# A change to a kernel

A Trainium2 kernel in raw Bass. Each change is traced through the code before it is run; then its result is given, and at the end why.

## The inputs

From the reference program:

~~~python
D_MODEL = 1024
BATCH = 1
SEQ = 1024
DEPTH = 1
DEC_BATCH = 1
DEC_SEQ = 64
PAST_LEN = 512
CHUNK = 64
HEAD_DIM = 64
A_HEADS = 8
A_KV = 2
IDX_HEADS = 4
IDX_DIM = 64
TOPK_MAX = 256
Q_BLOCK = 128
B_HEADS = 8
B_KV = 2
WINDOW = 128
W_CHUNKS = WINDOW // CHUNK
A_WIDTH = A_HEADS * HEAD_DIM
B_WIDTH = B_HEADS * HEAD_DIM
N_BUCKETS = 32
MAX_DISTANCE = 1024
EPS = 1e-6
NEG = -1e30
COL_NAMES = ('a_q', 'a_k', 'a_v', 'a_z', 'i_q', 'i_k', 'i_w', 'b_q', 'b_k', 'b_v', 'b_z', 'g_a', 'g_b')
COL_SIZES = (A_WIDTH, A_KV * HEAD_DIM, A_KV * HEAD_DIM, A_WIDTH, IDX_HEADS * IDX_DIM, IDX_DIM, IDX_HEADS,
             B_WIDTH, B_KV * HEAD_DIM, B_KV * HEAD_DIM, B_WIDTH, D_MODEL, D_MODEL)
IN_WIDTH = sum(COL_SIZES)
kernel_name = 'hybrid_dsa_swa_stream_step'
_drawn_inputs = setup_inputs
def setup_inputs(seed: int = 0) -> dict:
    key = jax.random.key(seed)
    ks = jax.random.split(key, 22)
    f32 = jnp.float32
    def nrm(k, shape, s=1.0):
        return s * jax.random.normal(k, shape, f32)
    wc = min(WINDOW, PAST_LEN)
    return {
        'x_prompt': nrm(ks[0], (BATCH, SEQ, D_MODEL)),
        'x_sample': nrm(ks[1], (DEC_BATCH, DEC_SEQ, D_MODEL)),
        'cache_a_k': nrm(ks[2], (DEPTH, DEC_BATCH, PAST_LEN, A_KV, HEAD_DIM)),
        'cache_a_v': nrm(ks[3], (DEPTH, DEC_BATCH, PAST_LEN, A_KV, HEAD_DIM)),
        'cache_a_ik': nrm(ks[4], (DEPTH, DEC_BATCH, PAST_LEN, IDX_DIM)),
        'cache_b_k': nrm(ks[5], (DEPTH, DEC_BATCH, wc, B_KV, HEAD_DIM)),
        'cache_b_v': nrm(ks[6], (DEPTH, DEC_BATCH, wc, B_KV, HEAD_DIM)),
        'c_prompt': nrm(ks[7], (BATCH, D_MODEL)),
        'c_sample': nrm(ks[8], (DEC_BATCH, D_MODEL)),
        'norm_g': 1.0 + nrm(ks[9], (DEPTH, D_MODEL), 0.05),
        'w_ada': nrm(ks[10], (DEPTH, D_MODEL, 3 * D_MODEL), 0.5 * D_MODEL ** -0.5),
        'b_ada': nrm(ks[11], (DEPTH, 3 * D_MODEL), 0.01),
        'w_in': nrm(ks[12], (DEPTH, D_MODEL, IN_WIDTH), D_MODEL ** -0.5),
        'a_q_norm': 1.0 + nrm(ks[13], (DEPTH, HEAD_DIM), 0.05),
        'a_k_norm': 1.0 + nrm(ks[14], (DEPTH, HEAD_DIM), 0.05),
        'b_q_norm': 1.0 + nrm(ks[15], (DEPTH, HEAD_DIM), 0.05),
        'b_k_norm': 1.0 + nrm(ks[16], (DEPTH, HEAD_DIM), 0.05),
        'b_sinks': nrm(ks[17], (DEPTH, B_HEADS)),
        'rel_bias': nrm(ks[18], (N_BUCKETS, A_HEADS + B_HEADS), 0.5),
        'w_oa': nrm(ks[19], (DEPTH, A_WIDTH, D_MODEL), A_WIDTH ** -0.5),
        'w_ob': nrm(ks[20], (DEPTH, B_WIDTH, D_MODEL), B_WIDTH ** -0.5),
        'w_out': nrm(ks[21], (DEPTH, D_MODEL, D_MODEL), D_MODEL ** -0.5),
    }
def setup_inputs(seed=0):
    import zlib
    import numpy as np
    out = dict(_drawn_inputs(seed))
    spreads = {}
    factors = {'cache_a_k': 5.068,
     'cache_a_v': 3.998,
     'cache_a_ik': 4.492,
     'b_ada': 4.099,
     'a_q_norm': 8.0,
     'b_q_norm': 43.38,
     'b_sinks': 64.0,
     'rel_bias': 6.302}
    for name, (base, spread) in spreads.items():
        noise = np.random.default_rng([zlib.crc32(name.encode()), seed]).standard_normal(out[name].shape)
        drawn = base * np.exp(spread * noise) if base else spread * noise
        out[name] = jnp.asarray(drawn.astype(out[name].dtype))
    for name, factor in factors.items():
        out[name] = (out[name] * factor).astype(out[name].dtype)
    return out
~~~

## The kernel

This version passes the check below. Parts that the changes do not touch are left out, as marked.

~~~python
import concourse.bass as bass
from concourse import mybir
from contextlib import ExitStack
F32 = mybir.dt.float32
F32R = mybir.dt.float32r
BF16 = mybir.dt.bfloat16
I32 = mybir.dt.int32
ALU = mybir.AluOpType
ACT = mybir.ActivationFunctionType
AX = mybir.AxisListType
D = 1024
KD = D // 128
SEQ, DEC, PAST, WIN = 1024, 64, 512, 128
TOK = SEQ + DEC
NT = SEQ // 128 + 1
SAMPLE = NT - 1
HD = 64
CHUNK = 64
IDX_W = 4 * HD + HD + 4
NAT_W = 1536
CW = 512
GROUPS = [(0, 384), (384, 384), (768, 320)]
NEG_BIG = 1e30
TAKEN = -3.0e38
KSEL, KSEL_S = 256, (PAST + DEC) // 4
BIAS_L = 1151
EPS = 1e-6
SBUF0 = 16512
def rows_of(t):
    return DEC if t == SAMPLE else 128
def keys_of(t):
    return PAST + DEC if t == SAMPLE else 128 * (t + 1)
def keys_b(t):
    return WIN + DEC if t == SAMPLE else (128 if t == 0 else 256)
def build_program(nc, t):
    ctx = ExitStack()
    with ctx:
        def at(name, shape, dt, offset):
            return nc.alloc_sbuf_tensor_at(name, shape, dt, offset=SBUF0 + offset)
        def sem(name):
            return ctx.enter_context(nc.semaphore(name))
        PS = ctx.enter_context(nc.psum_tensor("PS", [128, 8, 512], F32))
        def bank(b):
            return PS[:, b, :]
        HH = at("HH", [128, KD, TOK], F32R, 0)
        HL = at("HL", [128, KD, TOK], F32R, 34816)
        WB = 69632
        WH = [at(f"WH{i}", [128, KD, CW], F32R, WB + 32768 * i) for i in range(2)]
        WL = [at(f"WL{i}", [128, KD, CW], F32R, WB + 32768 * i + 16384) for i in range(2)]
        RAW = at("RAW", [128, 4, CW], F32, WB + 65536)
        XB = WB + 65536 + 8192
        XT = at("XT", [128, KD, TOK], F32, XB)
        IQT = at("IQT", [128, 4, TOK], F32R, XB)
        IKT = at("IKT", [128, 2, SEQ], F32R, XB + 17408)
        IKTS = at("IKTS", [128, 2, PAST + DEC], F32R, XB + 25600)
        STG = at("STG", [128, 3, CW], F32, XB)
        ZS = at("ZS", [128, 2, 384], F32, XB + 6144)
        ZC = at("ZC", [128, 2, 384], F32, XB + 9216)
        MASK = at("MASK", [128, 5184], BF16, XB + 24448)
        SCB = XB + 34816
        SC = at("SC", [128, 4800], F32, SCB)
        SM = SCB + 19200
        XNAT = [at(f"XN{i}", [128, D], F32, WB + 4096 * i) for i in range(8)] + \
               [at("XN8", [128, D], F32, 61440)]
        WADA = [at(f"WADA{k}", [128, 3 * D], F32, 12288 * k) for k in range(5)] + \
               [at(f"WADA{k}", [128, 3 * D], F32, WB + 32768 + 12288 * (k - 5)) for k in (5, 6)] + \
               [at("WADA7", [128, 3 * D], F32, SCB)]
        ONEH = at("ONEH", [32, BIAS_L], F32, WB + 32768 + 24576)
        BV = at("BV", [16, BIAS_L], F32, SCB + 12288)
        SQJ = at("SQJ", [128, D], F32, 65536)
        MROW = at("MROW", [2, 2 * D], F32, 61440)
        MROWG = at("MROWG", [2, D], F32, WB + 32768 + 24576)
        off = [SM]
        def small(name, shape, dt=F32, size=None):
            n = 1
            for s in shape[1:]:
                n *= s
            n *= 2 if dt == BF16 else 4
            h = at(name, shape, dt, off[0])
            off[0] += (n + 31) // 32 * 32
            return h
        IDF = small("IDF", [128, 128])
        IDR = small("IDR", [128, 128], F32R)
        IDB = small("IDB", [128, 128], BF16)
        GAM = small("GAM", [128, 4, HD])
        SINK = small("SINK", [128, 8])
        NSINK = small("NSINK", [128, 8])
        CS = small("CS", [128, KD, 2])
        CG = small("CG", [128, KD, 2])
        CSIL = small("CSIL", [128, KD, 2])
        NG = small("NG", [128, KD])
        BADA = small("BADA", [128, 24])
        RELB = small("RELB", [32, 16])
        MOD = small("MOD", [128, 24, 2])
        SCL = small("SCL", [128, KD, 2])
        SS = small("SS", [128, NT])
        RV = small("RV", [128, NT])
        RI = small("RI", [128, NT], I32)
        RT = small("RT", [128, NT])
        RY = small("RY", [128, NT])
        IW = small("IW", [128, NT, 4])
        GROW = small("GROW", [16, 128])
        M8 = small("M8", [128, 2, 8])
        NM = small("NM", [128, 2, 8])
        DEN = small("DEN", [128, 2, 8])
        ES = small("ES", [128, 2, 8])
        SD = small("SD", [128, 8])
        RDEN = small("RDEN", [128, 8])
        IN2 = [at(f"IN{i}", [128, 6, 2, HD], F32R, off[0] + 3072 * i) for i in range(2)]
        NIDX = at("NIDX", [128, 2, IDX_W], F32, off[0] + 6144)
        CIK = at("CIK", [128, 4, HD], F32, off[0] + 6144 + 2624)
        SSQ = at("SSQ", [128, NT * 20], F32, off[0] + 9792)
        RVQ = at("RVQ", [128, NT * 20], F32, off[0])
        RIQ = at("RIQ", [128, NT * 20], I32, off[0] + 768)
        RTQ = at("RTQ", [128, NT * 20], F32, off[0] + 1536)
        RYQ = at("RYQ", [128, NT * 20], F32, XB + 23552)
        assert SBUF0 + off[0] + 9792 + 720 <= 229344, off[0]
        BTA = at("BTA", [128, 8, 1024], F32, 0)
        BTB = at("BTB", [128, 8, 256], F32, 32768)
        KTA = at("KTA", [128, 2, 2, SEQ], F32R, 40960)
        KTAS = at("KTAS", [128, 2, 2, PAST + DEC], F32R, 57344)
        QKV = at("QKV", [128, 2, NAT_W], F32, WB)
        QS = at("QS", [128, 16, 2, HD], F32R, WB + 12288)
        KS = at("KS", [128, 4, 4, HD], F32R, WB + 20480)
        QT = [at("QT0", [128, 16, 128], F32R, WB + 24576), at("QT1", [128, 16, 128], F32R, WB + 65536)]
        KTB = at("KTB", [128, 2, 2, SEQ], F32R, 102400)
        KTBS = at("KTBS", [128, 2, 2, WIN + DEC], F32R, 118784)
        VA = at("VA", [128, 8, 128], F32, 121856)
        VAS = at("VAS", [128, 5, 128], F32, 125952)
        VB = at("VB", [128, 8, 128], F32, 128512)
        VBS = at("VBS", [128, 2, 128], F32, 132608)
        XNB = at("XNB", [128, 20, HD], F32, XB + 6144)
        XG = at("XG", [128, 20, HD], F32, XB + 12288)
        LG = [at("LG0", [128, 1024], F32, XB), at("LG1", [128, 1024], F32, XB + 17408)]
        ATTN = [at("ATTN0", [128, 512], F32, XB + 4096), at("ATTN1", [128, 512], F32, 66560)]
        PB = [at("PB0", [128, 1024], F32, SCB), at("PB1", [128, 1024], F32, SCB + 4096), at("PB2", [128, 1024], F32, off[0] + 4096)]
        ZT = at("ZT", [128, 4, 128], F32, XB + 21504)
        PT = at("PT", [128, 2, 1024], F32, SCB + 8192)
        KSC = at("KSC", [128, 2, 4, HD], F32R, SCB + 16384)
        ATS = at("ATS", [128, 2, 4, 128], F32, off[0])
        CK = at("CK", [128, 5, 128], F32, off[0] + 8192)
        ZH = at("ZH", [128, KD, TOK], F32R, 0)
        ZL = at("ZL", [128, KD, TOK], F32R, 34816)
        MH = at("MH", [128, KD, TOK], F32R, 69632)
        ML = at("ML", [128, KD, TOK], F32R, 104448)
        ZST = [at(f"ZST{g}", [128, KD, GROUPS[g][1]], F32, (WB, WB + 12288, 102400)[g]) for g in range(3)]
        WOH = [at("WOH0", [128, KD, 128], F32R, 135168), at("WOH1", [128, KD, 128], F32R, XB)]
        WOL = [at("WOL0", [128, KD, 128], F32R, 139264), at("WOL1", [128, KD, 128], F32R, XB + 4096)]
        ORAW = at("ORAW", [128, 2, KD, 128], F32, XB + 8192)
        GT = at("GT", [128, 3, 2, 384], F32, XB + 16384)
        TM = at("TM", [128, 2, 3, 384], F32, XB + 25600)
        GATE = at("GATE", [128, 2, D], F32, SCB)
        YW = 256
        NYC = D // YW
        UH = [at("UH0", [128, KD, YW], F32R, SCB + 8192)] + \
             [at(f"UH{i}", [128, KD, YW], F32R, 16384 * (i - 1)) for i in range(1, NYC)]
        UL = [at("UL0", [128, KD, YW], F32R, off[0])] + \
             [at(f"UL{i}", [128, KD, YW], F32R, 16384 * (i - 1) + 8192) for i in range(1, NYC)]
        UQ = [at("UQ0", [128, 2, YW], F32, SCB + 16384), at("UQ1", [128, 2, YW], F32, off[0] + 8192)]
        URAW = [at(f"URAW{i}", [128, KD, YW], F32, XB + 8192 * i) for i in range(2)]
        XR = at("XR", [128, 3, YW], F32, 57344)
        YT = at("YT", [128, 3, YW], F32, 57344 + 3072)
        YO = at("YO", [128, 3, YW], F32, 57344 + 6144)
        snat = nc.dram_tensor("snat", [TOK, NAT_W], F32).ap()
        gz = nc.dram_tensor("gz", [3 * D, TOK], F32).ap()
        attd = nc.dram_tensor("attd", [D, TOK], F32).ap()
        btad = nc.dram_tensor("btad", [128, 8, 1024], F32).ap()
        btbd = nc.dram_tensor("btbd", [128, 8, 256], F32).ap()
        bvd = nc.dram_tensor("bvd", [16, BIAS_L], F32).ap()
        gated = nc.dram_tensor("gated", [2 * KD, 128], F32).ap()
# ... lines 171 to 211 left out
        nat_copied = sem("nat_copied")
        z_pool = sem("z_pool")
        stg_out = [sem(f"stg_out{i}") for i in range(3)]
        kv_in = sem("kv_in")
        bta_in = sem("bta_in")
        zt_in = sem("zt_in")
        qkv_in = [sem(f"qkv_in{i}") for i in range(2)]
        rms_ready = sem("rms_ready")
# ... lines 220 to 232 left out
        tev_act = sem("tev_act")
# ... lines 234 to 259 left out
        SOFF = {}
        o = 0
        for tt in range(2, NT):
            SOFF[tt] = o
            o += keys_of(tt)
        MOFF = {}
        o = 0
        for tt in range(NT):
            MOFF[tt] = o
            o += keys_of(tt)
        def tcols(tt):
            return slice(128 * tt, 128 * tt + rows_of(tt))
        CHUNKS = [("idx", 0, IDX_W)]
# ... lines 273 to 275 left out
        NCH = len(CHUNKS)
        PIECES = []
# ... lines 278 to 282 left out
        NP = len(PIECES)
        PEND = [len([1 for c, _, _ in PIECES if c <= e]) for e in range(NCH)]
        ZP = [p for p, (c, j, w) in enumerate(PIECES) if w[0] == "z"]
        NST = [len([p for p in range(len(PIECES)) if p % 3 == i]) for i in range(3)]
        ITEMS = NT + PAST // 128
        SCORED = [tt for tt in range(2, NT)]
        SHEADS = [(tt, h) for tt in SCORED for h in range(4)]
        UNITS = [(tt, br, h) for tt in range(NT) for br in range(2) for h in range(8)]
        NU = len(UNITS)
        def unit_keys(u):
            tt, br, _ = UNITS[u]
            return keys_b(tt) if br else keys_of(tt)
        S0, S1 = -17, NU + 8
        TP = {s: [] for s in range(S0, S1)}
        for s in range(S0, S1):
            if 0 <= s - 2 < NU:
                for j in range((unit_keys(s - 2) + 511) // 512):
                    TP[s].append(("P", s - 2, j))
        for tt in range(NT):
            base = 16 * (tt - 1)
            for j in range(4):
                TP[base + 9 + j].append(("Q", tt, j))
            for j in range(2):
                TP[base + 13 + j].append(("K", tt, j))
        for i in range(5):
            TP[16 * (2 + i) + 6].append(("C", i, 0))
        for g in range(2 * NT):
            TP[8 * g + 13].append(("A", g // 2, g % 2))
        TQ = [(s, x) for s in range(S0, S1) for x in TP[s]]
        TIDX = {x: q for q, (_, x) in enumerate(TQ)}
        PREP0 = {16 * (tt - 1): tt for tt in range(NT)}
        CACHE_STEP = {16 * (2 + i) + 3: i for i in range(5)}
        def prep(s, after):
            return PREP0.get(s - after)
        def k_stores(tt):
            return tt + 1 + (tt >= SAMPLE - 1) + (tt >= SAMPLE)
        EV = []
        for q, (_, x) in enumerate(TQ):
            EV.append("V" if x[0] == "A" or sum(e == "V" for e in EV) <= sum(e == "S" for e in EV) else "S")
        def evacs(q):
            return EV[:q + 1].count("V"), EV[:q + 1].count("S")
        def wait_evacs(eng, q):
            v, a = evacs(q)
            if v:
                eng.wait_ge(tev_dve, v)
            if a:
                eng.wait_ge(tev_act, a)
        def wait_evac(eng, q):
            eng.wait_ge(tev_dve if EV[q] == "V" else tev_act, evacs(q)[EV[q] == "S"])
        def last_t(u):
            return TIDX[("P", u, (unit_keys(u) + 511) // 512 - 1)]
        def t_evac(eng, copy, x, done):
            q = TIDX[x]
            eng.wait_ge(tr_pe, q + 1)
            src = bank(4 + q % 2).rearrange("p (b n) -> p b n", b=4)
            if x[0] == "P":
                u, j = x[1], x[2]
                r, nk = rows_of(UNITS[u][0]), unit_keys(u) - 512 * j
                full, part = min(4, nk // 128), nk % 128 if nk < 512 else 0
                dst = PT[:, u % 2, 512 * j:512 * (j + 1)].rearrange("p (b n) -> p b n", b=4)
                if u >= 2:
                    eng.wait_ge(pv_pe, u - 1)
                if full:
                    last = copy(dst[:, 0:full, 0:r], src[:, 0:full, 0:r])
                if part:
                    last = copy(dst[0:part, full, 0:r], src[0:part, full, 0:r])
            elif x[0] == "Q":
                if x[1] >= 2:
                    eng.wait_ge(qk_pe, 16 * (x[1] - 1))
                r = rows_of(x[1])
                last = copy(QT[x[1] % 2][:, 4 * x[2]:4 * x[2] + 4, 0:r], src[:, :, 0:r])
            elif x[0] == "A":
                g, r = 2 * x[1] + x[2], rows_of(x[1])
                if g >= 2:
                    eng.wait_ge(att_out[g % 2], 16 * (g // 2))
                eng.wait_ge(zt_in, 16 * (g + 1))
                last = nc.vector.tensor_tensor(ATS[:, g % 2, :, 0:r], src[:, :, 0:r], ZT[:, :, 0:r], ALU.mult)
            else:
                if x[0] == "C":
                    dst = KTAS[:, :, :, 128 * x[1]:128 * (x[1] + 1)] if x[1] < 4 else KTBS[:, :, :, 0:WIN]
                elif x[1] == SAMPLE:
                    dst = KTBS[:, :, :, WIN:WIN + DEC] if x[2] else KTAS[:, :, :, PAST:PAST + DEC]
                else:
                    dst = (KTB if x[2] else KTA)[:, :, :, tcols(x[1])]
                r = rows_of(x[1]) if x[0] == "K" else 128
                last = copy(dst, bank(4 + q % 2).rearrange("p (a b n) -> p a b n", a=2, b=2)[:, :, :, 0:r])
            last.then_inc(done, 1)
        def rsqrt_chain(link, out, ss, v, i, tmp, scale):
            link(nc.vector.tensor_scalar(v, ss, scale, EPS, ALU.mult, ALU.add))
            link(nc.vector.tensor_scalar(i, v.bitcast(I32), 1, None, ALU.arith_shift_right))
            link(nc.vector.tensor_scalar(i, i, -1.0, float(0x5F3759DF), ALU.mult, ALU.add))
            for step in range(3):
                y = out if step else i.bitcast(F32)
                link(nc.vector.tensor_tensor(tmp, y, y, ALU.mult))
                link(nc.vector.tensor_tensor(tmp, tmp, v, ALU.mult))
                link(nc.vector.tensor_scalar(tmp, tmp, -0.5, 1.5, ALU.mult, ALU.add))
                link(nc.vector.tensor_tensor(out, y, tmp, ALU.mult))
        w_all_v = t["w_all"].rearrange("(k p) n -> p k n", p=128)
        N_SMALL = 12
        block = ctx.enter_context(nc.Block())
        @block.sync
        def _(sp):
            def raw_load(n):
                c, k = n // KD, n % KD
                if c >= NCH:
                    return
                if n >= 4:
                    sp.wait_ge(lo_done, n - 3)
                _, c0, cw = CHUNKS[c]
                sp.dma_start(RAW[:, n % 4, 0:cw], w_all_v[:, k, c0:c0 + cw]).then_inc(raw_in[n % 4], 16)
            for dst, src in ((CS[:], t["c_cols"]), (IDF[:], t["ident"]), (NG[:], t["ng_cols"]),
                             (BADA[:], t["bada_cols"]), (RELB[:], t["rel_bias"]), (ONEH[:], t["onehot"]),
                             (GAM[:], t["gammas"]), (SINK[:], t["sinks"])):
                sp.dma_start(dst, src).then_inc(consts_in, 16)
            for i in range(4):
                sp.dma_start(CIK[:, i, :], t["cache_ik"][128 * i:128 * (i + 1), :]).then_inc(consts_in, 16)
            for tt in range(NT):
                r = rows_of(tt)
                src = t["x_sample"] if tt == SAMPLE else t["x_prompt"][tcols(tt), :]
                sp.dma_start(XNAT[tt][0:r, :], src).then_inc(x_in[tt], 16)
            for k in range(KD):
                sp.dma_start(WADA[k][:], t["w_ada"][128 * k:128 * (k + 1), :]).then_inc(wada_in[k], 16)
# ... lines 405 to 412 left out
            sp.wait_ge(scratch_out, 32)
            sp.dma_start(btad.rearrange("p h j -> h p j"), bass.AP(bvd.tensor, 127, [[BIAS_L, 8], [-1, 128], [1, 1024]])).then_inc(bias_out, 16)
            sp.dma_start(btbd.rearrange("p h j -> h p j"), bass.AP(bvd.tensor, 8 * BIAS_L + 895, [[BIAS_L, 8], [-1, 128], [1, 256]])).then_inc(bias_out, 16)
            for i in range(ITEMS):
                if i < NT:
                    r = rows_of(i)
                    sp.wait_ge(idx_evac, i + 1)
                    dst = t["sa_ik"] if i == SAMPLE else t["pa_ik"][tcols(i), :]
                    sp.dma_start(dst, NIDX[0:r, i % 2, 256:320]).then_inc(ik_out[i % 2], 16)
                if 1 <= i <= KD:
                    raw_load(KD + i - 1 + 4)
            for p, (c, j, w) in enumerate(PIECES):
# ... lines 425 to 430 left out
                if w[0] == "nat":
                    r = rows_of(j)
                    sp.dma_start(snat[tcols(j), CW * (c - 1):CW * c], STG[0:r, p % 3, :]).then_inc(stg_out[p % 3], 16)
                else:
                    b = 4 * (c - 4) + w[1]
# ... lines 436 to 439 left out
                if c == NCH - 1 and j == 0:
# ... lines 441 to 443 left out
                    for tt in range(2):
                        sp.dma_start(QKV[:, tt, :], snat[tcols(tt), :]).then_inc(qkv_in[tt], 16)
                    for dst, src in ((t["pa_v"], snat[0:SEQ, 640:768]), (t["sa_v"], snat[SEQ:TOK, 640:768]),
                                     (t["pb_v"], snat[SEQ - WIN:SEQ, 1408:1536]),
                                     (t["sb_v"][0:WIN - DEC, :], t["cache_bv"][DEC:WIN, :]),
                                     (t["sb_v"][WIN - DEC:WIN, :], snat[SEQ:TOK, 1408:1536]),
                                     (t["sb_k"][0:WIN - DEC, :], t["cache_bk"][DEC:WIN, :])):
                        sp.dma_start(dst, src).then_inc(copy_out, 16)
            sp.wait_ge(bias_out, 32)
            sp.wait_ge(mask_done, NT)
            sp.wait_ge(piece_pe, NP)
            vp = snat[0:SEQ, :].rearrange("(n p) c -> p n c", p=128)
            sp.dma_start(CK[:, 0:4, :], t["cache_ak"].rearrange("(n p) c -> p n c", p=128)).then_inc(kv_in, 16)
            sp.dma_start(CK[:, 4, :], t["cache_bk"]).then_inc(kv_in, 16)
            sp.dma_start(BTA[:, :, 768:1024], btad[:, :, 768:1024]).then_inc(kv_in, 16)
            sp.dma_start(VA[:], vp[:, :, 640:768]).then_inc(kv_in, 16)
            sp.dma_start(BTB[:], btbd).then_inc(kv_in, 16)
            sp.dma_start(VB[:], vp[:, :, 1408:1536]).then_inc(kv_in, 16)
            sp.dma_start(VAS[:, 0:4, :], t["cache_av"].rearrange("(n p) c -> p n c", p=128)).then_inc(kv_in, 16)
            sp.dma_start(VAS[0:DEC, 4, :], snat[SEQ:TOK, 640:768]).then_inc(kv_in, 16)
            sp.dma_start(VBS[:, 0, :], t["cache_bv"]).then_inc(kv_in, 16)
            sp.dma_start(VBS[0:DEC, 1, :], snat[SEQ:TOK, 1408:1536]).then_inc(kv_in, 16)
            sp.dma_start(BTA[:, :, 0:768], btad[:, :, 0:768]).then_inc(bta_in, 16)
            for i in range(3):
                sp.wait_ge(stg_out[i], 16 * NST[i])
            wo_v = t["w_o"].rearrange("(k p) n -> p k n", p=128)
            att_v = attd.rearrange("(k p) n -> p k n", p=128)
            wout_v = t["w_out"].rearrange("(k p) n -> p k n", p=128)
            def o_load(j):
                if j >= KD:
                    return
                if j >= 2:
                    sp.wait_ge(ow_lo, j - 1)
                sp.dma_start(ORAW[:, j % 2, :, :], wo_v[:, :, 128 * j:128 * (j + 1)]).then_inc(oraw_in[j % 2], 16)
            def z_load(g):
                for i in range(2):
                    sp.wait_ge(att_out[i], 16 * min(3 * (g + 1), NT))
                g0, gn = GROUPS[g]
                sp.dma_start(ZST[g][:], att_v[:, :, g0:g0 + gn]).then_inc(z_in[g], 16)
            def early_loads():
                sp.wait_ge(qs_lo, NT)
                sp.wait_ge(tr_pe, TIDX[("K", SAMPLE, 1)] + 1)
                sp.wait_ge(k_out, 16 * k_stores(SAMPLE))
                sp.wait_ge(xn4_ready, NT)
                z_load(0)
                z_load(1)
                for j in range(2):
                    o_load(j)
            for s in range(S0, S1):
                if s == NU - 14:
                    early_loads()
                tt = prep(s, -1)
                if tt is not None and tt >= 2:
                    sp.wait_ge(xg_ready, tt - 1)
                    sp.dma_start(QKV[0:rows_of(tt), tt % 2, :], snat[tcols(tt), :]).then_inc(qkv_in[tt % 2], 16)
                if s % 8 == 0 and 0 <= s < NU:
                    g = s // 8
                    if g >= 1:
                        wait_evac(sp, TIDX[("A", (g - 1) // 2, (g - 1) % 2)])
                    sp.dma_start(ZT[:, :, 0:rows_of(g // 2)],
                                 gz[512 * (g % 2):512 * (g % 2) + 512, tcols(g // 2)].rearrange("(b p) n -> p b n", p=128)).then_inc(zt_in, 16)
                tt = prep(s, 7)
                if tt is not None:
                    r = rows_of(tt)
                    sp.wait_ge(xn4_ready, tt + 1)
                    dst = t["sa_k"] if tt == SAMPLE else t["pa_k"][tcols(tt), :]
                    sp.dma_start(dst, XNB[0:r, 8:10, :]).then_inc(k_out, 16)
                    if tt == SAMPLE:
                        sp.dma_start(t["sb_k"][WIN - DEC:WIN, :], XNB[0:r, 18:20, :]).then_inc(k_out, 16)
                    if tt == SAMPLE - 1:
                        sp.dma_start(t["pb_k"], XNB[0:r, 18:20, :]).then_inc(k_out, 16)
                for x in TP.get(s - 1, []):
                    if x[0] == "A":
                        tt, br = x[1], x[2]
                        g = 2 * tt + br
                        wait_evac(sp, TIDX[x])
                        sp.dma_start(attd[512 * br:512 * (br + 1), tcols(tt)].rearrange("(b p) n -> p b n", p=128),
                                     ATS[:, g % 2, :, 0:rows_of(tt)]).then_inc(att_out[g % 2], 16)
# ... lines 522 to 539 left out
            def u_load(c):
                if c >= 3:
                    sp.wait_ge(u_lo, KD * (c - 1))
                sp.dma_start(URAW[c % 2][:], wout_v[:, :, YW * c:YW * (c + 1)]).then_inc(uraw_in[c % 2], 16)
            def x_load(i):
                if i >= NYC * NT:
                    return
                c, tt = i // NT, i % NT
                if i >= 3:
                    sp.wait_ge(y_add, i - 2)
                src = t["x_sample"] if tt == SAMPLE else t["x_prompt"][tcols(tt), :]
                sp.dma_start(XR[0:rows_of(tt), i % 3, :], src[:, YW * c:YW * (c + 1)]).then_inc(xr_in[i % 3], 16)
            for i in range(3):
                x_load(i)
            u_load(1)
            u_load(2)
            for i in range(NYC * NT):
# ... lines 557 to 561 left out
                dst = t["y_sample"] if tt == SAMPLE else t["y_prompt"][tcols(tt), :]
                sp.dma_start(dst[:, YW * c:YW * (c + 1)], YO[0:rows_of(tt), i % 3, :]).then_inc(y_out[i % 3], 16)
            for i in range(3):
                sp.wait_ge(y_out[i], 16 * NYC * NT // 3)
# ... lines 566 to 569 left out
        def u_low(pool, c):
            for k in range(KD):
                pool.wait_ge(u_hi, KD * c + k + 1)
                nc.gpsimd.tensor_tensor(UL[c][:, k, :], URAW[c % 2][:, k, :], UH[c][:, k, :].bitcast(F32), ALU.subtract).then_inc(u_lo, 1)
        @block.gpsimd
        def _(pool):
            def w_lo(n):
                c, k = n // KD, n % KD
                if c >= NCH:
                    return
                cw = CHUNKS[c][2]
                pool.wait_ge(hi_done, n + 1)
                nc.gpsimd.tensor_tensor(WL[c % 2][:, k, 0:cw], RAW[:, n % 4, 0:cw],
                                        WH[c % 2][:, k, 0:cw].bitcast(F32), ALU.subtract).then_inc(lo_done, 1)
# ... lines 584 to 610 left out
            pool.wait_ge(z_pool, len(ZP))
            pool.wait_ge(rms_ready, 1)
            for s in range(S0, S1):
                tt = prep(s, 1)
                if tt is not None:
                    r = rows_of(tt)
                    q = QKV[0:r, tt % 2, :]
# ... lines 618 to 626 left out
                        pool.wait_ge(qs_lo, tt)
                    nc.gpsimd.tensor_tensor(XNB[0:r, :, :], XG[0:r, :, :],
                                            RYQ[0:r, 20 * tt:20 * tt + 20].unsqueeze(2).broadcast_to([r, 20, HD]), ALU.mult).then_inc(xn4_ready, 1)
                tt = prep(s, 7)
                if tt is not None:
                    r = rows_of(tt)
                    pool.wait_ge(qs_hi, tt + 1)
# ... lines 634 to 675 left out
        def _(act):
            def w_hi(n):
                c, k = n // KD, n % KD
                if c >= NCH:
                    return
                cw = CHUNKS[c][2]
                act.wait_ge(raw_in[n % 4], 16 * (n // 4 + 1))
                if k == 0 and c == 2:
                    act.wait_ge(idx_pe, NT)
                if k == 0 and c >= 3:
                    act.wait_ge(piece_pe, PEND[c - 2])
                nc.scalar.activation(WH[c % 2][:, k, 0:cw], RAW[:, n % 4, 0:cw], ACT.Copy).then_inc(hi_done, 1)
# ... lines 688 to 697 left out
            act.wait_ge(ada_done, 1)
            nc.scalar.copy(MROW[:, D:2 * D], PS[0:2, 4:6, :].rearrange("p b n -> p (b n)")).then_inc(mrow_act, 1)
            for k in range(KD):
                act.wait_ge(h_ready, k + 1)
                nc.scalar.activation(HH[:, k, :], XT[:, k, :], ACT.Copy).then_inc(hh_done, 1)
            def relus(tt):
                for h in range(4):
                    n = SHEADS.index((tt, h))
                    r, nk = rows_of(tt), keys_of(tt)
                    act.wait_ge(score_pe, n + 1)
                    v = PS[0:r, 4 + 2 * (n % 2):6 + 2 * (n % 2), :].rearrange("p b n -> p (b n)")[:, 0:nk]
                    nc.scalar.activation(v, v, ACT.Relu, scale=HD ** -0.5 * 0.5).then_inc(relu_done, 1)
            for i in range(ITEMS + 1):
# ... lines 711 to 719 left out
                if i >= 1:
# ... lines 721 to 729 left out
                    else:
                        dst = IKTS[:, :, 128 * (j - NT):128 * (j - NT + 1)]
                    nc.scalar.activation(dst, bank(3)[:, 0:256].rearrange("p (h n) -> p h n", h=2)[:, :, 0:r], ACT.Copy).then_inc(idx_tev, 1)
                    if 2 <= j < SAMPLE:
                        relus(j)
            relus(SAMPLE)
            def high_parts(tt):
                r = rows_of(tt)
                act.wait_ge(xn4_ready, tt + 1)
                if tt >= 1:
                    act.wait_ge(tr_pe, TIDX[("K", tt - 1, 1)] + 1)
                    act.wait_ge(qs_lo, tt)
                for b in range(2):
                    nc.scalar.activation(QS[0:r, 8 * b:8 * b + 8, 0, :], XNB[0:r, 10 * b:10 * b + 8, :], ACT.Copy)
                    for d in range(2):
                        last = nc.scalar.activation(KS[0:r, 2 * b:2 * b + 2, d, :], XNB[0:r, 10 * b + 8:10 * b + 10, :], ACT.Copy)
                last.then_inc(qs_hi, 1)
            def nat_evac(c, j, p):
                r = rows_of(j)
                nc.scalar.activation(STG[0:r, p % 3, :], bank(p % 4)[0:r, :], ACT.Copy).then_inc(nat_copied, 1)
                act.wait_ge(nat_copied, p + 1)
                blocks = [b for b in range(8) if (8 * (c - 1) + b) % 12 < 10]
                for b in blocks:
                    f = 8 * (c - 1) + b
                    head = 10 * (f // 12) + f % 12
                    v = bank(p % 4)[0:r, HD * b:HD * (b + 1)]
                    last = nc.scalar.activation(v, v, ACT.Square, accum_out=SSQ[0:r, 20 * j + head:20 * j + head + 1])
                last.then_inc(piece_ev, 1)
            for p, (c, j, w) in enumerate(PIECES):
# ... lines 759 to 773 left out
                if j < KD:
                    w_hi(KD * (c + 1) + j)
                if c == NCH - 1 and j == 9:
                    high_parts(0)
            for s in range(S0, S1):
                if s == -8:
                    act.wait_ge(kv_in, 160)
                    act.wait_ge(mask_done, NT)
                if 0 <= s < NU:
                    u = s
                    tt, br, h = UNITS[u]
                    r, nk = rows_of(tt), unit_keys(u)
# ... lines 786 to 788 left out
                    nc.scalar.activation(PB[u % 3][0:r, 0:nk], LG[u % 2][0:r, 0:nk], ACT.Exp, scale=-1.0,
                                         bias=NM[0:r, br, h:h + 1], accum_out=DEN[0:r, br, h:h + 1]).then_inc(exp_done, 1)
                if s % 16 == 0 and 16 <= s <= NU:
                    g = s // 16 - 1
                    act.wait_ge(sink_sum, g + 1)
                    nc.scalar.activation(ES[0:rows_of(g), 0, :], SD[0:rows_of(g), :], ACT.Exp).then_inc(sink_act, 1)
                tt = prep(s, 7)
                if tt is not None and tt >= 1:
                    high_parts(tt)
                if s in CACHE_STEP:
                    i = CACHE_STEP[s]
                    if i >= 1:
                        act.wait_ge(tr_pe, TIDX[("C", i - 1, 0)] + 1)
                    for d in range(2):
                        last = nc.scalar.activation(KSC[:, :, d, :], CK[:, i, :].rearrange("p (h d) -> p h d", h=2), ACT.Copy)
                    last.then_inc(cache_hi, 1)
                for x in TP[s]:
                    if EV[TIDX[x]] == "S":
                        t_evac(act, nc.scalar.copy, x, tev_act)
            act.wait_ge(oraw_in[0], 16)
            act.wait_ge(qk_pe, NU)
            nc.scalar.activation(WOH[0][:], ORAW[:, 0, :, :], ACT.Copy).then_inc(ow_hi, 1)
            act.wait_ge(pv_pe, NU)
            for g in range(3):
                g0, gn = GROUPS[g]
# ... lines 814 to 838 left out
        def _(dve):
            V = nc.vector
            steps = [0]
            def link(ins):
                steps[0] += 1
                ins.then_inc(dve_step, 1)
                dve.wait_ge(dve_step, steps[0])
# ... lines 846 to 879 left out
            def h_low(k):
                dve.wait_ge(hh_done, k + 1)
                V.tensor_tensor(HL[:, k, :], XT[:, k, :], HH[:, k, :].bitcast(F32), ALU.subtract).then_inc(hl_done, 1)
            for k in range(KD):
                V.tensor_scalar(XT[:, k, 0:SEQ], XT[:, k, 0:SEQ], SCL[:, k, 0:1], MOD[:, k, 0:1], ALU.mult, ALU.add)
                V.tensor_scalar(XT[:, k, SEQ:TOK], XT[:, k, SEQ:TOK], SCL[:, k, 1:2], MOD[:, k, 1:2], ALU.mult, ALU.add).then_inc(h_ready, 1)
                if k >= 1:
                    h_low(k - 1)
# ... lines 888 to 924 left out
            def pick_rounds(tiles, rounds, unroll):
                n = len(tiles)
                with dve.Fori(0, rounds // unroll):
                    for un in range(unroll):
                        for a, tt in enumerate(tiles):
                            r, w = rows_of(tt), SC[0:rows_of(tt), SOFF[tt]:SOFF[tt] + keys_of(tt)]
                            if un > 0:
                                dve.wait_ge(sel_step, 2 * n * un - n + a + 1)
                            V.max(M8[0:r, a, :], w).then_inc(sel_step, 1)
                        for a, tt in enumerate(tiles):
                            r, w = rows_of(tt), SC[0:rows_of(tt), SOFF[tt]:SOFF[tt] + keys_of(tt)]
                            dve.wait_ge(sel_step, 2 * n * un + a + 1)
                            V.match_replace(w, M8[0:r, a, :], w, TAKEN).then_inc(sel_step, 1)
                    dve.wait_ge(sel_step, 2 * n * unroll)
                    dve.sem_clear(sel_step)
                for tt in tiles:
                    mask(tt)
            def mask(tt):
                r, nk = rows_of(tt), keys_of(tt)
                V.tensor_scalar(MASK[0:r, MOFF[tt]:MOFF[tt] + nk], SC[0:r, SOFF[tt]:SOFF[tt] + nk],
                                -2.0e38, NEG_BIG, ALU.is_gt, ALU.mult).then_inc(mask_done, 1)
# ... lines 946 to 954 left out
            V.tensor_scalar(ry, ry, -HD ** -0.5, None, ALU.mult).then_inc(rms_ready, 1)
            pick_rounds((SAMPLE,), KSEL_S // 8, 3)
            for s in range(S0, S1):
                if s == -8:
                    dve.wait_ge(kv_in, 160)
                    dve.wait_ge(mask_done, NT)
                    V.memset(BTB[0:CHUNK, :, 192:256], NEG_BIG)
                    link(V.memset(BTB[CHUNK:128, :, 0:64], NEG_BIG))
                if s == 32:
                    dve.wait_ge(bta_in, 16)
                if 0 <= s < NU:
                    u = s
                    tt, br, h = UNITS[u]
                    r, nk = rows_of(tt), unit_keys(u)
                    if br == 0:
                        j0 = 384 if tt == SAMPLE else 896 - 128 * tt
                        bias, init = BTA[0:r, h, j0:j0 + nk], 3.0e38
                    else:
                        j0 = 128 if tt == 0 else 0
# ... lines 974 to 990 left out
                if (s - 11) % 8 == 0 and 11 <= s <= NU + 3:
# ... lines 992 to 1000 left out
                    if g >= 2:
                        dve.wait_ge(tr_pe, TIDX[("A", (g - 2) // 2, br)] + 1)
                    V.tensor_tensor(ATTN[br][0:r, :].rearrange("p (h d) -> p h d", h=8),
                                    bank(6 + br)[0:r, :].rearrange("p (h d) -> p h d", h=8),
# ... lines 1005 to 1030 left out
        def _(pe):
            T = nc.tensor
            def three(out, wh, wl, mh, ml, first, last):
                T.matmul(out, wh, mh, start=first, stop=False)
                T.matmul(out, wh, ml, start=False, stop=False)
                return T.matmul(out, wl, mh, start=False, stop=last)
# ... lines 1037 to 1115 left out
            for p, (c, j, w) in enumerate(PIECES):
# ... lines 1117 to 1120 left out
                H, L = WH[c % 2], WL[c % 2]
# ... lines 1122 to 1130 left out
                last.then_inc(piece_pe, 1)
            pe.wait_ge(piece_ev, NP)
            pe.wait_ge(mask_done, NT)
            pe.wait_ge(kv_in, 160)
            for s in range(S0, S1):
                if 0 <= s < NU:
                    u = s
                    tt, br, h = UNITS[u]
                    r, nk = rows_of(tt), unit_keys(u)
                    if h == 0:
                        wait_evacs(pe, TIDX[("K", tt, 1)])
                    if u >= 2:
                        pe.wait_ge(min_done, u - 1)
# ... lines 1144 to 1234 left out
_OUTS = [((1, SEQ, D)), ((1, DEC, D)),
         (1, 1, SEQ, 2, HD), (1, 1, SEQ, 2, HD), (1, 1, SEQ, HD), (1, 1, WIN, 2, HD), (1, 1, WIN, 2, HD),
         (1, 1, DEC, 2, HD), (1, 1, DEC, 2, HD), (1, 1, DEC, HD), (1, 1, WIN, 2, HD), (1, 1, WIN, 2, HD)]
_OUT_NAMES = ["y_prompt", "y_sample", "pa_k", "pa_v", "pa_ik", "pb_k", "pb_v", "sa_k", "sa_v", "sa_ik", "sb_k", "sb_v"]
_OUT_SHAPES = [(SEQ, D), (DEC, D), (SEQ, 128), (SEQ, 128), (SEQ, HD), (WIN, 128), (WIN, 128),
               (DEC, 128), (DEC, 128), (DEC, HD), (WIN, 128), (WIN, 128)]
def kernel(**inputs):
# ... lines 1242 to 1248 left out
    def cols(v):
        return np.ascontiguousarray(v.reshape(-1, 128).T)
# ... lines 1251 to 1271 left out
    for name, a in arrays.items():
        a = np.ascontiguousarray(a)
        ins[f"in_{name}"] = a
        t[name] = nc.dram_tensor(f"in_{name}", a.shape, mybir.dt.from_np(a.dtype), kind="ExternalInput").ap()
    for name, shape in zip(_OUT_NAMES, _OUT_SHAPES):
        t[name] = nc.dram_tensor(f"out_{name}", shape, F32, kind="ExternalOutput").ap()
# ... lines 1278 to 1281 left out
~~~

## The check

Each version is built for the chip and then run in the instruction-level simulator with its race detector on. The run must end, and the outputs must be finite and agree with the reference within bounds. A version can fail by a data race, a semaphore race, a deadlock, NaN or inf, wrong values, a read of memory that it has not written, or a refusal by the build. The simulator fills memory that was never written with NaN and refuses most reads of bytes that still belong to an earlier tile.

## Change 1, to the kernel above

~~~diff
--- before.py
+++ after.py
@@ -212,8 +212,9 @@
         nat_copied = sem("nat_copied")
         z_pool = sem("z_pool")
         stg_out = [sem(f"stg_out{i}") for i in range(3)]
-        kv_in = sem("kv_in")
-        bta_in = sem("bta_in")
+        kva_in = sem("kva_in")
+        kvb_in = sem("kvb_in")
+        rest_in = sem("rest_in")
         zt_in = sem("zt_in")
         qkv_in = [sem(f"qkv_in{i}") for i in range(2)]
         rms_ready = sem("rms_ready")
@@ -292,7 +293,7 @@
         def unit_keys(u):
             tt, br, _ = UNITS[u]
             return keys_b(tt) if br else keys_of(tt)
-        S0, S1 = -17, NU + 8
+        S0, S1 = -22, NU + 8
         TP = {s: [] for s in range(S0, S1)}
         for s in range(S0, S1):
             if 0 <= s - 2 < NU:
@@ -307,11 +308,12 @@
         for i in range(5):
             TP[16 * (2 + i) + 6].append(("C", i, 0))
         for g in range(2 * NT):
-            TP[8 * g + 13].append(("A", g // 2, g % 2))
+            TP[8 * g + 15].append(("A", g // 2, g % 2))
         TQ = [(s, x) for s in range(S0, S1) for x in TP[s]]
         TIDX = {x: q for q, (_, x) in enumerate(TQ)}
         PREP0 = {16 * (tt - 1): tt for tt in range(NT)}
-        CACHE_STEP = {16 * (2 + i) + 3: i for i in range(5)}
+        CACHE_STEP = {16 * (2 + i): i for i in range(5)}
+        LOAD_AT, NORM_AT, SPLIT_AT = -6, -4, 4
         def prep(s, after):
             return PREP0.get(s - after)
         def k_stores(tt):
@@ -453,17 +455,16 @@
             sp.wait_ge(mask_done, NT)
             sp.wait_ge(piece_pe, NP)
             vp = snat[0:SEQ, :].rearrange("(n p) c -> p n c", p=128)
-            sp.dma_start(CK[:, 0:4, :], t["cache_ak"].rearrange("(n p) c -> p n c", p=128)).then_inc(kv_in, 16)
-            sp.dma_start(CK[:, 4, :], t["cache_bk"]).then_inc(kv_in, 16)
-            sp.dma_start(BTA[:, :, 768:1024], btad[:, :, 768:1024]).then_inc(kv_in, 16)
-            sp.dma_start(VA[:], vp[:, :, 640:768]).then_inc(kv_in, 16)
-            sp.dma_start(BTB[:], btbd).then_inc(kv_in, 16)
-            sp.dma_start(VB[:], vp[:, :, 1408:1536]).then_inc(kv_in, 16)
-            sp.dma_start(VAS[:, 0:4, :], t["cache_av"].rearrange("(n p) c -> p n c", p=128)).then_inc(kv_in, 16)
-            sp.dma_start(VAS[0:DEC, 4, :], snat[SEQ:TOK, 640:768]).then_inc(kv_in, 16)
-            sp.dma_start(VBS[:, 0, :], t["cache_bv"]).then_inc(kv_in, 16)
-            sp.dma_start(VBS[0:DEC, 1, :], snat[SEQ:TOK, 1408:1536]).then_inc(kv_in, 16)
-            sp.dma_start(BTA[:, :, 0:768], btad[:, :, 0:768]).then_inc(bta_in, 16)
+            sp.dma_start(BTA[:, :, 896:1024], btad[:, :, 896:1024]).then_inc(kva_in, 16)
+            sp.dma_start(VA[:, 0:2, :], vp[:, 0:2, 640:768]).then_inc(kva_in, 16)
+            sp.dma_start(BTB[:], btbd).then_inc(kvb_in, 16)
+            sp.dma_start(VB[:], vp[:, :, 1408:1536]).then_inc(kvb_in, 16)
+            for dst, src in ((VA[:, 2:8, :], vp[:, 2:8, 640:768]), (BTA[:, :, 0:896], btad[:, :, 0:896]),
+                             (CK[:, 0:4, :], t["cache_ak"].rearrange("(n p) c -> p n c", p=128)), (CK[:, 4, :], t["cache_bk"]),
+                             (VAS[:, 0:4, :], t["cache_av"].rearrange("(n p) c -> p n c", p=128)),
+                             (VAS[0:DEC, 4, :], snat[SEQ:TOK, 640:768]),
+                             (VBS[:, 0, :], t["cache_bv"]), (VBS[0:DEC, 1, :], snat[SEQ:TOK, 1408:1536])):
+                sp.dma_start(dst, src).then_inc(rest_in, 16)
             for i in range(3):
                 sp.wait_ge(stg_out[i], 16 * NST[i])
             wo_v = t["w_o"].rearrange("(k p) n -> p k n", p=128)
@@ -492,17 +493,17 @@
             for s in range(S0, S1):
                 if s == NU - 14:
                     early_loads()
-                tt = prep(s, -1)
+                tt = prep(s, LOAD_AT)
                 if tt is not None and tt >= 2:
                     sp.wait_ge(xg_ready, tt - 1)
                     sp.dma_start(QKV[0:rows_of(tt), tt % 2, :], snat[tcols(tt), :]).then_inc(qkv_in[tt % 2], 16)
-                if s % 8 == 0 and 0 <= s < NU:
-                    g = s // 8
+                if s % 8 == 0 and 8 <= s < NU + 8:
+                    g = s // 8 - 1
                     if g >= 1:
                         wait_evac(sp, TIDX[("A", (g - 1) // 2, (g - 1) % 2)])
                     sp.dma_start(ZT[:, :, 0:rows_of(g // 2)],
                                  gz[512 * (g % 2):512 * (g % 2) + 512, tcols(g // 2)].rearrange("(b p) n -> p b n", p=128)).then_inc(zt_in, 16)
-                tt = prep(s, 7)
+                tt = prep(s, SPLIT_AT)
                 if tt is not None:
                     r = rows_of(tt)
                     sp.wait_ge(xn4_ready, tt + 1)
@@ -611,7 +612,7 @@
             pool.wait_ge(z_pool, len(ZP))
             pool.wait_ge(rms_ready, 1)
             for s in range(S0, S1):
-                tt = prep(s, 1)
+                tt = prep(s, NORM_AT)
                 if tt is not None:
                     r = rows_of(tt)
                     q = QKV[0:r, tt % 2, :]
@@ -627,7 +628,7 @@
                         pool.wait_ge(qs_lo, tt)
                     nc.gpsimd.tensor_tensor(XNB[0:r, :, :], XG[0:r, :, :],
                                             RYQ[0:r, 20 * tt:20 * tt + 20].unsqueeze(2).broadcast_to([r, 20, HD]), ALU.mult).then_inc(xn4_ready, 1)
-                tt = prep(s, 7)
+                tt = prep(s, SPLIT_AT)
                 if tt is not None:
                     r = rows_of(tt)
                     pool.wait_ge(qs_hi, tt + 1)
@@ -776,9 +777,14 @@
                 if c == NCH - 1 and j == 9:
                     high_parts(0)
             for s in range(S0, S1):
-                if s == -8:
-                    act.wait_ge(kv_in, 160)
+                if s == 0:
+                    act.wait_ge(kva_in, 32)
                     act.wait_ge(mask_done, NT)
+                if s == 16:
+                    act.wait_ge(rest_in, 128)
+                for x in TP[s]:
+                    if EV[TIDX[x]] == "S":
+                        t_evac(act, nc.scalar.copy, x, tev_act)
                 if 0 <= s < NU:
                     u = s
                     tt, br, h = UNITS[u]
@@ -792,7 +798,7 @@
                     g = s // 16 - 1
                     act.wait_ge(sink_sum, g + 1)
                     nc.scalar.activation(ES[0:rows_of(g), 0, :], SD[0:rows_of(g), :], ACT.Exp).then_inc(sink_act, 1)
-                tt = prep(s, 7)
+                tt = prep(s, SPLIT_AT)
                 if tt is not None and tt >= 1:
                     high_parts(tt)
                 if s in CACHE_STEP:
@@ -802,9 +808,6 @@
                     for d in range(2):
                         last = nc.scalar.activation(KSC[:, :, d, :], CK[:, i, :].rearrange("p (h d) -> p h d", h=2), ACT.Copy)
                     last.then_inc(cache_hi, 1)
-                for x in TP[s]:
-                    if EV[TIDX[x]] == "S":
-                        t_evac(act, nc.scalar.copy, x, tev_act)
             act.wait_ge(oraw_in[0], 16)
             act.wait_ge(qk_pe, NU)
             nc.scalar.activation(WOH[0][:], ORAW[:, 0, :, :], ACT.Copy).then_inc(ow_hi, 1)
@@ -955,13 +958,15 @@
             V.tensor_scalar(ry, ry, -HD ** -0.5, None, ALU.mult).then_inc(rms_ready, 1)
             pick_rounds((SAMPLE,), KSEL_S // 8, 3)
             for s in range(S0, S1):
-                if s == -8:
-                    dve.wait_ge(kv_in, 160)
+                if s == 0:
+                    dve.wait_ge(kva_in, 32)
                     dve.wait_ge(mask_done, NT)
+                if s == 6:
+                    dve.wait_ge(kvb_in, 32)
                     V.memset(BTB[0:CHUNK, :, 192:256], NEG_BIG)
                     link(V.memset(BTB[CHUNK:128, :, 0:64], NEG_BIG))
-                if s == 32:
-                    dve.wait_ge(bta_in, 16)
+                if s == 16:
+                    dve.wait_ge(rest_in, 128)
                 if 0 <= s < NU:
                     u = s
                     tt, br, h = UNITS[u]
@@ -1131,8 +1136,13 @@
                 last.then_inc(piece_pe, 1)
             pe.wait_ge(piece_ev, NP)
             pe.wait_ge(mask_done, NT)
-            pe.wait_ge(kv_in, 160)
             for s in range(S0, S1):
+                if s == 0:
+                    pe.wait_ge(kva_in, 32)
+                if s == 8:
+                    pe.wait_ge(kvb_in, 32)
+                if s == 16:
+                    pe.wait_ge(rest_in, 128)
                 if 0 <= s < NU:
                     u = s
                     tt, br, h = UNITS[u]
~~~

### Trace

1. Hunks in order.
- Semaphores: `kv_in` and `bta_in` go; `kva_in`, `kvb_in`, `rest_in` come.
- `S0` moves from -17 to -22; `S1 = NU + 8` stays.
- The "A" transposes move from step 8g+13 to 8g+15.
- `CACHE_STEP` moves 3 steps earlier. `LOAD_AT=-6`, `NORM_AT=-4`, `SPLIT_AT=4` replace -1, 1, 7.
- SP: the loads of CK, BTA, VA, BTB, VB, VAS, VBS are regrouped. QKV load step, ZT load step (now 8g+8) and k-store step move.
- Pool: norm and split steps move.
- ACT: waits split over steps 0 and 16; its share of `t_evac` goes to the head of the step.
- DVE: waits at 0, 6, 16; BTB memsets at 6.
- PE: the wait on `kv_in` before the loop becomes waits at 0, 8, 16.

2. Counts of the new semaphores. `kva_in`: BTA 896:1024 and VA 0:2, 32 in all; waits ask for 32. `kvb_in`: BTB and VB, 32; waits 32. `rest_in`: the tuple holds VA, BTA, CK, CK, VAS, VAS, VBS, VBS, eight DMAs, 128; waits 128. Every wait is for the full total, so an intermediate count (DMAs finish out of order) can satisfy none.

3. Does each consumer wait for its bytes? Steps 0..7 are tile 0, branch 0: `j0 = 896`, nk = 128, columns 896..1023, which are in `kva_in`. Steps 8..15 use BTB and VB: DVE waited at 6, PE at 8. Step 16 is tile 1, `j0 = 768`: DVE waits `rest_in` there. PV of tile 0 uses VA block 0; VA 2:8 is in `rest_in`. CK is read at `CACHE_STEP` 32, after ACT's wait at 16. Nothing is read early.

4. Do the removed early waits uncover an overwrite? Q transposes for tile 0 sit at -16+9 = -7, before any kv wait. Their evacuations wait on `tr_pe`, and PE entered its loop after `piece_ev` NP and `mask_done` NT, so QT0 and KTA are written after the projections ended. ACT writes PB in the SC region only from step 0, after `mask_done`. The BTB memsets at step 6 follow `kvb_in`, and the wait in `link` on the second completes both, since both are DVE; branch 1 reads begin two steps later. This holds.

5. Prep schedule, tile 0: load -22, norm -20, split -12, Q at -7; all inside the range from -22. Tile 1: load -6 (only tt>=2 loads), norm -4, split 4, Q at 9. Tile 8: load 106, norm 108, split 116, Q 121..124, K 125, 126. `high_parts(1)` at step 4 waits `tr_pe` for K of tile 0, at step -2: earlier. Pool's norm of tile 1 at -4 waits `qs_lo` 1, produced by its own split at -12. SP's load of tile 2 at step 10 waits `xg_ready` 1, from the norm of tile 0 at -20. No cycle among these.

6. Cache: KSC parts at 32+16i, C transpose at 38+16i; the ACT guard for i waits the transpose of i-1 at 22+16i. Ordered.

7. ACT evacuation before the exponential. At step s it waits for P of unit s-2, whose exponential was issued two steps before. PE's step body is partly left out, so its internal order cannot be read; no printed line makes a transpose of step s depend on the exponential of step s. No finding.

8. ZT. The load of g is at 8g+8 and waits for the evacuation of A(g-1), at 8g+7. A(g) evacuates at 8g+15 with `zt_in` 16(g+1). Last: s = 144, g = 17, allowed by `s < NU + 8` = 152. Eighteen loads, all present. ATTN: DVE writes g at 8g+11 after the transpose of A(g-2) at 8g-1. Fine.

9. Now the ends of the ranges. g runs 0..17, NU = 9·2·8 = 144, S1 = 152, steps run -22..151. `TP[8 * g + 15]` for g = 17 is TP[151]: the key exists, and PE and DVE, which follow TP[s], handle it at s = 151. Question: is its result stored? SP stores with `for x in TP.get(s - 1, [])`, inside `for s in range(S0, S1)`. For g = 0: A at 15, store at 16. For g = 16: A at 143, store at 144. For g = 17: A at 151, store needs s = 152, and the loop ends at 151. Before the change A(17) stood at 149 and its store at 150. The last store is therefore never issued by this loop.

10. Who counts on it? The store increments `att_out[g % 2]`. `att_out[0]` gets g = 0,2,..,16: nine stores, 144. `att_out[1]` gets g = 1,3,..,15: eight, 128. `z_load(g)` waits `att_out[i]` for `16 * min(3 * (g + 1), NT)`. Group 0: 48; group 1: 96, at `early_loads` in step 130, when A(11), stored at 104, has long been issued; both satisfied. Group 2: min(9, 9)·16 = 144 on both. `att_out[1]` stops at 128. `early_loads` calls only groups 0 and 1; the call for group 2 falls in omitted lines after the loop, but `ZST[2]` has no other printed filler, and ACT loops over all three groups after `pv_pe`.

11. Could omitted lines issue that store? The omitted lines after the loop are not altered by the diff, and with the old schedule the loop itself issued all eighteen stores; an extra one there would have been a duplicate. Nothing printed supplies it. SP then waits for 144 forever, so group 2's load, and the output projection behind it, never come.

12. Other ends: DVE's guard for A(17) waits `att_out[1]` 16·8 = 128, which g = 15's store at 136 supplies; so the evacuation itself finishes. The normalisation at 8g+11 = 147 is unchanged.

13. Weighing. Load splitting, prep shifts and ZT timing close on their counts. The move of A by two steps pushes the last SP store one step past 151, the last step under the unchanged `S1`, on every schedule. It leaves `att_out[1]` 16 short of the wait in `z_load(2)`. The forecast is a hang of SP at that wait, with ACT and PE then starved of the third group; no race was seen that would come first.

Verdict before the run: it deadlocks (chance of passing: 4 in 100).

### Result

The version deadlocked.

~~~text
DeadlockException: Deadlock detected!
simulate(): machine quiescent with 22 timeline(s) still parked — deadlock:
  core 0 I-11253: parked on SemWait { wait: SyncWait { sync_type: semaphore, id: 198, ant_name: Some("az_lo"), wait_mode: sem_ge_imm, wait_value: Some(6), wait_reg: None }, receive_overhead_ns: 12 }
  core 0 I-1429: parked on SemWait { wait: SyncWait { sync_type: semaphore, id: 208, ant_name: Some("m_hi"), wait_mode: sem_ge_imm, wait_value: Some(1), wait_reg: None }, receive_overhead_ns: 35 }
  core 0 I-3493: parked on SemWait { wait: SyncWait { sync_type: semaphore, id: 194, ant_name: Some("z_in2"), wait_mode: sem_ge_imm, wait_value: Some(16), wait_reg: None }, receive_overhead_ns: 8 }
[cut]
~~~

## Trying a fix

Steps 9 and 10 found it. `z_in2` stuck below 16 fits `z_load(2)` never getting past `att_out[1]` at 144; SP's own wait is in the cut part. Step 152 must exist, so `S1` needs `NU + 9`; this keeps the "A" steps at 8g+15.

~~~diff
--- before.py
+++ after.py
@@ -294,5 +294,5 @@
             tt, br, _ = UNITS[u]
             return keys_b(tt) if br else keys_of(tt)
-        S0, S1 = -22, NU + 8
+        S0, S1 = -22, NU + 9
         TP = {s: [] for s in range(S0, S1)}
         for s in range(S0, S1):
~~~

Step 152 makes SP store A(17), so `att_out[1]` reaches 144. `TP[152]` is empty, `s < NU + 8` keeps ZT at eighteen loads, and no prep, cache or normalisation step falls on 152. The risk is the tail that the hang hid: ATTN1 and ZT are used two steps later, and ZL overlaps ATTN1 while GT overlaps ZT. Their guards are partly left out; they likely wait on counts rather than steps, so a pass is favoured. Chance of passing: 86 in 100.

The patched version passed the check.

The run confirms that one more step ends the deadlock and that no second fault shows; the patched version was not run on a chip. The patch cures the fault and gives up nothing. "Step 152 must exist" holds only while SP stores through `TP.get(s - 1, [])`; a last store inside step 151 is another place, untested. That `z_load(2)` is called, and that the tail's guards count, were guesses at left-out lines.

## Why change 1 failed

The rule comes from the code: a wait whose last increment is never issued cannot pass. Before the change the "A" transpose of g = 17 stood at 149 and its store at 150, so the old end of the loop left one step to spare. A chip would hang too (not run); the Trainium skill's page on debugging hangs lists unsatisfiable semaphore waits as a cause.

The trace in hindsight. The forecast was right. Step 9 decided it, by carrying the moved transpose to its store, and step 10 gave the shortfall. Steps 2, 3, 8 and 12 hold when recounted: eight DMAs in `rest_in`, the last ZT load at 144, and the guard of 128 fed by the store at 136.

Step 10 rested on omitted lines for the call of `z_load(2)`, and step 11 for the absence of another store; the results support both. Step 7 left PE's order inside a step open, and step 9 assumed that PE follows `TP[s]` to 151; the patched version keeps the same order of evacuations and passed, so no deadlock arises there. The trace named no second fault, and none showed.

To carry over. When a change moves an item later in a step schedule, check that the loop's end bound still covers every consumer that acts a step after it, for the last index, and count the semaphore that the consumer raises.
